# A change to a kernel

A Trainium2 kernel in Tile. Each change is traced through the code before it is run; then its result is given, and at the end why.

## The inputs

From the reference program:

~~~python
D_MODEL = 1024
BATCH = 1
SEQ = 512
DEPTH = 2
MEM_LEN = 256
MLA_HEADS = 6
MLA_NOPE = 64
MLA_ROPE = 32
MLA_V = 64
MLA_Q_RANK = 256
MLA_KV_RANK = 128
ROPE_THETA = 10000.0
DIFF_HEADS = 6
DIFF_HD = 32
MOBA_HEADS = 4
MOBA_HD = 64
MOBA_BLOCK = 256
MOBA_TOPK = 3
MOBA_Q_CHUNK = 32
Q_BLOCK = 128
CROSS_HEADS = 4
CROSS_HD = D_MODEL // CROSS_HEADS
D_FF = 4 * D_MODEL
EPS = 1e-6
NEG = -1e30
N_ALIBI = DIFF_HEADS + MOBA_HEADS
C_Q = MLA_Q_RANK
C_KV = MLA_KV_RANK
C_KR = MLA_ROPE
C_DIFF = DIFF_HEADS * 2 * DIFF_HD
C_MOBA = MOBA_HEADS * MOBA_HD
D_IN = C_Q + C_KV + C_KR + 3 * C_DIFF + 3 * C_MOBA
D_MIX = MLA_HEADS * MLA_V + DIFF_HEADS * 2 * DIFF_HD + MOBA_HEADS * MOBA_HD
kernel_name = "hymba_style_mla_diff_moba_trunk"
_drawn_inputs = setup_inputs
def setup_inputs(seed: int = 0) -> dict:
    key = jax.random.key(seed)
    k = jax.random.split(key, 24)
    L = DEPTH
    f32 = jnp.float32
    nrm = lambda kk, shape, scale: jax.random.normal(kk, shape, f32) * scale
    gain = lambda kk, shape: 1.0 + 0.02 * jax.random.normal(kk, shape, f32)
    offset = jax.random.randint(k[2], (BATCH, 1), 0, 1024, dtype=jnp.int32)
    positions = offset + jnp.arange(SEQ, dtype=jnp.int32)[None, :]
    return {
        "x": nrm(k[0], (BATCH, SEQ, D_MODEL), 1.0),
        "mem": nrm(k[1], (BATCH, MEM_LEN, D_MODEL), 1.0),
        "positions": positions,
        "attn_norm": gain(k[3], (L, D_MODEL)),
        "w_in": nrm(k[4], (L, D_MODEL, D_IN), D_MODEL ** -0.5),
        "mla_q_norm": gain(k[5], (L, MLA_Q_RANK)),
        "mla_w_uq": nrm(k[6], (L, MLA_Q_RANK, MLA_HEADS * (MLA_NOPE + MLA_ROPE)), MLA_Q_RANK ** -0.5),
        "mla_kv_norm": gain(k[7], (L, MLA_KV_RANK)),
        "mla_w_ukv": nrm(k[8], (L, MLA_KV_RANK, MLA_HEADS * (MLA_NOPE + MLA_V)), MLA_KV_RANK ** -0.5),
        "diff_lambda_q1": nrm(k[9], (L, DIFF_HD), 0.1),
        "diff_lambda_k1": nrm(k[10], (L, DIFF_HD), 0.1),
        "diff_lambda_q2": nrm(k[11], (L, DIFF_HD), 0.1),
        "diff_lambda_k2": nrm(k[12], (L, DIFF_HD), 0.1),
        "diff_sub_norm": gain(k[13], (L, 2 * DIFF_HD)),
        "w_out": nrm(k[14], (L, D_MIX, D_MODEL), D_MIX ** -0.5),
        "cross_norm": gain(k[15], (L, D_MODEL)),
        "mem_norm": gain(k[16], (L, D_MODEL)),
        "cross_wq": nrm(k[17], (L, D_MODEL, D_MODEL), D_MODEL ** -0.5),
        "cross_wkv": nrm(k[18], (L, D_MODEL, 2 * D_MODEL), D_MODEL ** -0.5),
        "cross_wo": nrm(k[19], (L, D_MODEL, D_MODEL), D_MODEL ** -0.5),
        "mlp_norm": gain(k[20], (L, D_MODEL)),
        "mlp_w1": nrm(k[21], (L, D_MODEL, D_FF), D_MODEL ** -0.5),
        "mlp_w2": nrm(k[22], (L, D_FF, D_MODEL), D_FF ** -0.5),
        "final_norm": gain(k[23], (D_MODEL,)),
    }
def setup_inputs(seed=0):
    import zlib
    import numpy as np
    out = dict(_drawn_inputs(seed))
    spreads = {}
    factors = {'attn_norm': 3.059,
     'mla_q_norm': 8.0,
     'mla_kv_norm': 8.0,
     'diff_lambda_q1': 4.641,
     'diff_lambda_k1': 8.0,
     'diff_sub_norm': 5.104,
     'cross_norm': 8.0,
     'mem_norm': 8.0,
     'final_norm': 2.873}
    for name, (base, spread) in spreads.items():
        noise = np.random.default_rng([zlib.crc32(name.encode()), seed]).standard_normal(out[name].shape)
        drawn = base * np.exp(spread * noise) if base else spread * noise
        out[name] = __import__('jax').numpy.asarray(drawn.astype(out[name].dtype))
    for name, factor in factors.items():
        out[name] = (out[name] * factor).astype(out[name].dtype)
    return out
~~~

## The kernel

This version passes the check below. Parts that the changes do not touch are left out, as marked.

~~~python
import math
import numpy as np
import concourse.bass as bass
import concourse.tile as tile
from concourse import mybir
from concourse.masks import make_identity
F32 = mybir.dt.float32
F32R = mybir.dt.float32r
I32 = mybir.dt.int32
AF = mybir.ActivationFunctionType
ALU = mybir.AluOpType
P = 128
D = 1024
KT = 8
S = 512
NQ = 4
MEM = 256
L = 2
MLA_H = 6
DIFF_H = 6
MOBA_H = 4
EPS = 1e-6
MASK = -1e30
FAR = -2.56e32
TOP = 3.0e38
N_ALIBI = DIFF_H + MOBA_H
SLOPES = [float(np.float32(2.0 ** (-8.0 * (h + 1) / N_ALIBI))) for h in range(N_ALIBI)]
KEY_COL = [0, 512, 896, 1152, 1280]
# ... lines 29 to 34 left out
MAGIC = 12582912.0
class Filler:
    def __init__(self):
        self.todo = []
        self.over = {None}
    def add(self, name, steps, after=None):
        self.todo.append((name, steps, after))
    def step(self):
        try:
            return next(self.todo[0][1])
        except StopIteration:
            self.todo.pop(0)
            return 0
    def run(self, time):
        busy = False
        while self.todo and self.todo[0][2] in self.over and time > 0:
            time -= self.step()
            busy = True
        return busy
    def drain(self, name=None):
        while any(n == name for n, _, _ in self.todo) if name else self.todo:
            assert self.todo[0][2] in self.over
            self.step()
class Norm:
    def __init__(self):
        self.waiting = []
    def then(self, call):
        if self.waiting is None:
            call()
        else:
            self.waiting.append(call)
class Trunk:
    def __init__(self, nc, tc, pools, a, out):
        self.nc, self.tc, self.a, self.out = nc, tc, a, out
        self.const, self.sb, self.ps = pools
        self.n = 0
        self.label = "x"
        self.wcount = 0
        self.last_pe = None
        self.hooks = []
        self.fast_sums = False
    def name(self, s):
        self.n += 1
        return f"{s}_{self.label}_{self.n}"
    def pair(self, tag):
        return self.sb.tile([P, 2, S], F32R, tag=tag, name=self.name(tag), bufs=self.bufs[tag])
    def tmp(self):
        return self.sb.tile([P, S], F32, tag="tmp", name=self.name("tmp"), bufs=self.bufs["tmp"])
    def small(self, w):
        tag = "small" if w <= 8 else "tmp"
        w0 = 8 if w <= 8 else S
        return self.sb.tile([P, w0], F32, tag=tag, name=self.name("small"), bufs=self.bufs[tag])[:, :w]
    def psum(self, tag):
        return self.ps.tile([P, S], F32, tag=tag, name=self.name(tag), bufs=self.pbufs[tag])
    def split(self, hi, lo, x, gain=None):
        nc = self.nc
        if gain is None:
            nc.scalar.copy(hi, x)
            nc.vector.tensor_tensor(lo, x, hi.bitcast(F32), ALU.subtract)
        else:
            nc.scalar.activation(hi, x, AF.Copy, scale=gain)
            nc.vector.scalar_tensor_tensor(lo, x, gain, hi.bitcast(F32), ALU.mult, ALU.subtract)
    def weights(self, src):
        nc = self.nc
        n = src.shape[1]
        with self.tc.high_priority(offset=self.whp):
            raw = self.sb.tile([P, S], F32, tag="raw", name=self.name("raw"), bufs=self.bufs["raw"])[:, :n]
            nc.sync.dma_start(raw, src)
            w = self.pair("w")[:, :, :n]
            nc.scalar.copy(w[:, 0, :], raw)
            self.wcount += 1
            eng = nc.gpsimd if self.pool_lo(self.wcount) else nc.vector
            eng.tensor_tensor(w[:, 1, :], raw, w[:, 0, :].bitcast(F32), ALU.subtract)
        return w
    def pool_lo(self, n):
        return n % 2 == 0
    def in_order(self, ins, hold=True):
        if self.last_pe is not None and (hold and self.level >= 1 or self.level == 2):
            self.tc.add_manual_dep(ins.ins, self.last_pe,
                                   mybir.DependencyInfo(mybir.DependencyClass.NoSync, mybir.DependencyReason.DATA),
                                   reason="program order")
        self.last_pe = ins.ins.name
    def mm(self, out, lhs, rhs, start, stop, hold=True):
        self.in_order(self.nc.tensor.matmul(out, lhs, rhs, start=start, stop=stop), hold)
    def transpose(self, out, x):
        self.in_order(self.nc.tensor.transpose(out, x, self.ident))
    def mm3(self, out, lhs, rhs, first, last):
        mm = self.mm
        mm(out, lhs[0], rhs[0], start=first, stop=False, hold=False)
        mm(out, lhs[0], rhs[1], start=False, stop=False, hold=False)
        mm(out, lhs[1], rhs[0], start=False, stop=last, hold=False)
    def proj_steps(self, src, x, n=S, order=range(KT)):
        o = self.psum("mm")
        ws = {}
        for j, k in enumerate(order):
            if k // 4 not in ws:
                g = k // 4
                ws[g] = self.weights(src[:, g * S:(g + 1) * S])
            w = ws[k // 4]
            ks = slice(k % 4 * P, (k % 4 + 1) * P)
            self.mm3(o[:, :n], (w[:, 0, ks], w[:, 1, ks]), x(k), j == 0, j == KT - 1)
            self.tick(n / S)
            yield 3 * n / 2.4
        return o
    def proj(self, src, x, n=S, order=range(KT)):
        return self.run_all(self.proj_steps(src, x, n, order))
    def after(self, ticks, call):
        self.hooks.append([ticks, call])
    def tick(self, n=1):
        for h in self.hooks:
            h[0] -= n
        while any(h[0] <= 0 for h in self.hooks):
            h = next(h for h in self.hooks if h[0] <= 0)
            self.hooks.remove(h)
            h[1]()
    def flush(self):
        while self.hooks:
            self.tick(min(h[0] for h in self.hooks))
    @staticmethod
    def run_all(steps):
        while True:
            try:
                next(steps)
            except StopIteration as e:
                return e.value
    def rsqrt(self, out, x, cols):
        nc = self.nc
        y = self.small(cols)
        nc.gpsimd.tensor_tensor(y, x, self.mhalf[:, :cols], ALU.pow)
        z = self.small(cols)
        nc.vector.tensor_tensor(z, y, y, ALU.mult)
        nc.vector.tensor_tensor(z, z, x, ALU.mult)
        nc.vector.tensor_scalar(z, z, -0.5, 1.5, ALU.mult, ALU.add)
        nc.vector.tensor_tensor(out, y, z, ALU.mult)
    def column_sums(self, sq, ones, ntok, w):
        o = self.psum("t")
        for j in range(ntok):
            self.mm(o[:, j * w:(j + 1) * w], sq[:, j * P:(j + 1) * P], ones, True, True)
        return o
    def row_bcast(self, col, ntok, heads=1, tag="t"):
        o = self.psum(tag)
        if heads > 1:
            w = self.tmp()
            g = ntok * heads
            self.nc.vector.tensor_copy(w.rearrange("p (g d) -> p g d", g=g),
                                       col[:, :g].unsqueeze(2).to_broadcast([P, g, P // heads]))
        for j in range(ntok):
            if heads == 1:
                src = col[:, j:j + 1].to_broadcast([P, P])
            else:
                src = w[:, j * P:(j + 1) * P]
            self.transpose(o[:, j * P:(j + 1) * P], src)
        return o
    def rms_cols(self, sq, ntok, width, bufs):
        ms = self.column_sums(sq, self.ones2, ntok, 2)
        v = self.small(NQ)
        self.nc.vector.tensor_scalar(v[:, :ntok], ms[:, :2 * ntok:2], 1.0 / width, EPS, ALU.mult, ALU.add)
        r = self.sb.tile([P, NQ], F32, tag=f"rcol{bufs}", name=self.name("rcol"), bufs=bufs)
        self.rsqrt(r[:, :ntok], v[:, :ntok], ntok)
        return r
    def norm(self, sq, ntok, bufs):
        n = Norm()
        def columns():
            n.col = self.rms_cols(sq, ntok, D, bufs)
            self.after(self.chain, rows)
        def rows():
            b = self.row_bcast(n.col, ntok)
            w = ntok * P
            n.rows = self.sb.tile([P, w], F32, tag=f"rows{bufs}", name=self.name("rows"), bufs=bufs)
            self.nc.scalar.copy(n.rows, b[:, :w])
            for call in n.waiting:
                call()
            n.waiting = None
        self.after(3, columns)
        return n
    def sum_squares_start(self):
        self.sq = None
    def sum_squares_add(self, x, last):
        nc = self.nc
        s = self.tmp()
        n = x.shape[1]
        nc.scalar.activation(s[:, :n], x, AF.Square)
        if self.sq is not None:
            eng = nc.vector if last or self.fast_sums else nc.gpsimd
            eng.tensor_tensor(s[:, :n], s[:, :n], self.sq[:, :n], ALU.add)
        self.sq = s
    def norm_input(self, k, gain, tag="A"):
        p = self.pair(tag)
        x = self.h[k]
        self.split(p[:, 0, :], p[:, 1, :], x, gain[:, k:k + 1])
        self.sum_squares_add(x, k == KT - 1)
        return p
    def setup(self):
        nc, a, const = self.nc, self.a, self.const
        self.h = []
        for k in range(KT):
            t = const.tile([P, S], F32, name=f"h{k}")
            nc.scalar.dma_start(t, a["xT"][k])
            self.h.append(t)
        self.ident = const.tile([P, P], F32, name="ident")
        make_identity(nc, self.ident)
        self.ones2 = const.tile([P, 2], F32, name="ones2")
        nc.vector.memset(self.ones2, 1.0)
        self.halves = const.tile([P, 2], F32, name="halves")
        nc.vector.memset(self.halves, 0.0)
        nc.vector.memset(self.halves[0:64, 0:1], 1.0)
        nc.vector.memset(self.halves[64:128, 1:2], 1.0)
        self.mhalf = const.tile([P, 8], F32, name="mhalf")
        nc.vector.memset(self.mhalf, -0.5)
        self.gains = {}
        for name, w in (("g_attn", L * KT), ("g_q", L * 2), ("g_kv", L), ("g_sub", L), ("g_cross", L * KT),
                        ("g_mem", L * KT), ("g_mlp", L * KT), ("g_final", KT)):
            t = const.tile([P, w], F32, name=name)
            nc.gpsimd.dma_start(t, a[name])
            self.gains[name] = t
        for l in range(L):
            li = 0.8 - 0.6 * math.exp(-0.3 * l)
            g = self.gains["g_sub"][:, l:l + 1]
            nc.vector.tensor_scalar_mul(g, g, 1.0 - li)
        self.qscale = const.tile([P, 5], F32, name="qscale")
        for t in range(5):
            for e in range(2):
                h = 2 * t + e
                d = 32 if t < 3 else 64
                nc.vector.memset(self.qscale[64 * e:64 * e + 64, t:t + 1], d ** -0.5 / SLOPES[h])
    def setup_lambda(self):
# ... lines 261 to 270 left out
        self.neg_lam = const.tile([P, L], F32, name="neg_lam")
# ... lines 272 to 276 left out
    def setup_rotary(self):
        nc, const = self.nc, self.const
        pc = self.pos_col = const.tile([P, NQ], I32, name="pos_col")
        nc.gpsimd.dma_start(pc, self.a["pos_col"])
        inv = const.tile([P, 16], F32, name="inv")
        for j in range(16):
            nc.gpsimd.memset(inv[:, j:j + 1], INV[j])
        pf = const.tile([P, NQ], F32, name="pos_f")
# ... lines 285 to 291 left out
        high, low = self.small(64), self.small(64)
        nc.vector.tensor_scalar(high, turns, 1.0 / 2048.0, MAGIC, ALU.mult, ALU.add)
        nc.vector.tensor_scalar(high, high, MAGIC, 2048.0, ALU.subtract, ALU.mult)
        nc.vector.tensor_tensor(low, turns, high, ALU.subtract)
        r = ang
        for c in (PI2_1, PI2_2, PI2_3):
            for part in (high, low):
                r2 = self.small(64)
                nc.vector.scalar_tensor_tensor(r2, part, -c, r, ALU.mult, ALU.add)
                r = r2
        again = self.small(64)
        nc.vector.tensor_scalar(again, r, 1.0 / (2 * math.pi), MAGIC, ALU.mult, ALU.add)
        nc.vector.tensor_scalar_sub(again, again, MAGIC)
        for c in (PI2_1, PI2_2, PI2_3):
            r2 = self.small(64)
            nc.vector.scalar_tensor_tensor(r2, again, -c, r, ALU.mult, ALU.add)
            r = r2
        rc = self.small(64)
        nc.vector.tensor_scalar(rc, r, math.pi, -math.pi, ALU.min, ALU.max)
        sin, cos, ab = self.small(64), self.small(64), self.small(64)
        nc.scalar.activation(sin, rc, AF.Sin)
        nc.vector.scalar_tensor_tensor(ab, rc, -1.0, rc, ALU.mult, ALU.min)
        nc.vector.tensor_scalar_add(ab, ab, math.pi / 2)
        nc.scalar.activation(cos, ab, AF.Sin)
        nsin = self.small(64)
        nc.vector.tensor_scalar_mul(nsin, sin, -1.0)
        def v(t):
            return t.rearrange("p (i f) -> p i f", f=16)
        def table(name, groups, scale):
            t = self.tmp().rearrange("p (i c) -> p i c", c=P)
            for j, src in enumerate(groups):
                dst = t[:, :, 16 * j:16 * j + 16]
                if src is None:
                    nc.vector.memset(dst, scale)
                else:
                    nc.vector.tensor_scalar_mul(dst, v(src), scale)
            def turn():
                o = self.psum("t")
                for i in range(NQ):
                    self.transpose(o[:, i * P:(i + 1) * P], t[:, i, :])
                nc.scalar.copy(res, o)
            res = const.tile([P, S], F32, name=name)
            self.after(12, turn)
            return res
        rope = [cos, cos, nsin, sin]
        one = [None] * 4
        sc = 96.0 ** -0.5
        self.tab_q = table("tab_q", one + rope, sc)
        self.tab_k = table("tab_k", [nsin, sin, nsin, sin, cos, cos, cos, cos], 1.0)
    def setup_distances(self):
        nc, a, const = self.nc, self.a, self.const
        pc = self.pos_col
        tri = const.tile([P, S], F32, name="causal")
        nc.gpsimd.memset(tri, 0.0)
        nc.gpsimd.affine_select(tri[:, S - P:], tri[:, S - P:], [[-1, P]], ALU.is_ge, MASK, base=0,
                                channel_multiplier=1)
        self.causal = tri
        pr = self.sb.tile([P, S], I32, tag="tmp", name="pos_row", bufs=self.bufs["tmp"])
        nc.gpsimd.dma_start(pr, a["pos_row"].to_broadcast([P, S]))
        parts = []
        for src, w, kind in ((pr, S, "row"), (pc, NQ, "col")):
            got = []
            for op, arg in ((ALU.arith_shift_right, 12), (ALU.bitwise_and, 4095)):
                if kind == "row":
                    i = self.sb.tile([P, S], I32, tag="tmp", name=self.name("pi"), bufs=self.bufs["tmp"])
                    f = self.tmp()
                else:
                    i = const.tile([P, NQ], I32, name=self.name("pi"))
                    f = const.tile([P, NQ], F32, name=self.name("pf"))
                nc.vector.tensor_single_scalar(i, src, arg, op)
                nc.vector.tensor_copy(f, i)
                got.append(f)
            parts.append(got)
        (rh, rl), (ch, cl) = parts
        self.dneg = []
        for i in range(NQ):
            n = (i + 1) * P
            d = const.tile([P, n], F32, name=f"dneg{i}")
            t = self.tmp()
            nc.vector.tensor_scalar(t[:, :n], rh[:, :n], ch[:, i:i + 1], 4096.0, ALU.subtract, ALU.mult)
            u = self.tmp()
            nc.vector.scalar_tensor_tensor(u[:, :n], rl[:, :n], cl[:, i:i + 1], t[:, :n], ALU.subtract, ALU.add)
            nc.vector.scalar_tensor_tensor(d, u[:, :n], -1.0, u[:, :n], ALU.mult, ALU.min)
            nc.gpsimd.affine_select(d[:, n - P:], d[:, n - P:], [[-1, P]], ALU.is_ge, FAR, base=0,
                                    channel_multiplier=1)
            self.dneg.append(d)
    def evict_values(self, ps):
        nc = self.nc
        v = self.pair("B").rearrange("p a s -> p (a s)").rearrange("p (t j d) -> p t j d", j=4, d=64)
        src = ps.rearrange("p (t e d) -> p t e d", e=2, d=64)
        hi, lo = v[:, :, 0::3, :], v[:, :, 1:3, :]
        nc.scalar.copy(hi, src)
        nc.vector.tensor_tensor(lo, src, hi.bitcast(F32), ALU.subtract)
        return v
    def scores(self, i, q, k, bias, slope):
        nc = self.nc
        n = (i + 1) * P
        s = self.psum("s")
        qs = slice(i * P, (i + 1) * P)
        self.mm3(s[:, :n], (q(0, qs), q(1, qs)), (k(0, slice(0, n)), k(1, slice(0, n))), True, True)
        t = self.tmp()
        st = self.small(2)
        nc.vector.tensor_tensor_reduce(out=t[:, :n], in0=s[:, :n], in1=bias, scale=-slope, scalar=TOP,
                                       op0=ALU.add, op1=ALU.min, accum_out=st[:, 0:1])
        nc.scalar.activation(t[:, :n], t[:, :n], AF.Exp, bias=st[:, 0:1], scale=-1.0, accum_out=st[:, 1:2])
        return t, st[:, 1:2]
# ... lines 398 to 413 left out
    def prob_tile(self):
        return self.sb.tile([P, 2, KEY_COL[NQ]], F32R, tag="pt", name=self.name("pt"), bufs=self.bufs["pt"])
    def mix(self, v, e, pt, o):
        nc = self.nc
        ps = self.psum("o")
        for j in range(NQ):
            lhs = v()[:, j, 2 * e:2 * e + 2, :].rearrange("p a d -> p (a d)")
            for part in range(2):
                self.mm(ps[:, j * P:], lhs, pt[:, part, KEY_COL[j]:KEY_COL[j + 1]], j == 0 and part == 0,
                        j == NQ - 1 and part == 1)
        mine, other = (slice(0, 64), slice(64, 128)) if e == 0 else (slice(64, 128), slice(0, 64))
        t = self.tmp()
        nc.scalar.copy(t[mine, :], ps[other, :])
        nc.vector.tensor_tensor(o[mine, :], ps[mine, :], t[mine, :], ALU.add)
    def finish_pair(self, o):
        p = self.pair("B")
        self.split(p[:, 0, :], p[:, 1, :], o)
        return p
    def head_units(self, maps, bias, slope, v, e, o, mixed, done=None):
        nc = self.nc
        st = {}
        def start(i):
            n = (i + 1) * P
            got = [self.scores(i, q, k, bias(i), slope) for q, k in maps]
            t, sm = got[0]
            if len(maps) == 1:
                r = self.small(1)
                nc.vector.reciprocal(r, sm)
                nc.vector.tensor_scalar_mul(t[:, :n], t[:, :n], r)
            else:
                t2, s2 = got[1]
                nc.vector.scalar_tensor_tensor(t[:, :n], t2[:, :n], mixed(i, sm, s2), t[:, :n], ALU.mult, ALU.add)
            st[i] = t
        def finish(i):
            if i == 0:
                st["pt"] = self.prob_tile()
            self.transpose_probs(i, st[i], st["pt"])
        def tail():
            self.mix(v, e, st["pt"], o())
            if done is not None:
                done()
        return [(lambda i=i: start(i), lambda i=i: finish(i), tail if i == NQ - 1 else None) for i in range(NQ)]
    def pipeline(self, units, fill, fill_time):
        started, tails = [], []
        for u in units + [None] * (self.skew + 1):
            late = tails
            tails = []
            if u is not None:
                u[0]()
                started.append(u)
            if not fill.run(fill_time):
                self.tick(2)
            if len(started) > self.skew or (u is None and started):
                _, finish, tail = started.pop(0)
                finish()
                if tail is not None:
                    tails.append(tail)
            for t in late:
                t()
        for t in tails:
            t()
    def mixer(self, l):
        nc, a = self.nc, self.a
        hn = self.hn
        outs = [None] * KT
        fill = Filler()
        def x(k):
            return hn[k][:, 0, :], hn[k][:, 1, :]
        def latent_steps(srcs, gain, width):
            cs = []
            sq = None
            for j, src in enumerate(srcs):
                ps = yield from self.proj_steps(src, x)
                c = self.tmp()
                nc.scalar.copy(c, ps)
                s = self.tmp()
                nc.scalar.activation(s, c, AF.Square)
                if sq is not None:
                    nc.vector.tensor_tensor(s, s, sq, ALU.add)
                sq = s
                cs.append(c)
            res = [None] * len(cs)
            def columns():
                ms = self.column_sums(sq, self.ones2, NQ, 2)
                v, f = self.small(NQ), self.small(NQ)
                nc.vector.tensor_tensor(v, self.hnorm.col, self.hnorm.col, ALU.mult)
                nc.vector.scalar_tensor_tensor(v, v, 1.0 / width, ms[:, :2 * NQ:2], ALU.mult, ALU.mult)
                nc.vector.tensor_scalar_add(v, v, EPS)
                self.rsqrt(f, v, NQ)
                nc.vector.tensor_tensor(f, f, self.hnorm.col, ALU.mult)
                self.after(self.chain, lambda: rows(f))
            def rows(f):
                b = self.row_bcast(f, NQ)
                for j, c in enumerate(cs):
                    nc.vector.scalar_tensor_tensor(c, c, gain[:, j:j + 1], b, ALU.mult, ALU.mult)
                    res[j] = self.pair("B")
                    self.split(res[j][:, 0, :], res[j][:, 1, :], c)
            self.after(2, lambda: self.hnorm.then(columns))
            return res
        def kv_steps():
            self.ckv = yield from latent_steps([a["w_in"][l, 0]], self.gains["g_kv"][:, l:l + 1], 128)
            ps = yield from self.proj_steps(a["w_in"][l, 1], x)
            t, u = self.tmp(), self.tmp()
            nc.vector.tensor_tensor(t[64:128], ps[64:128], self.tab_k[64:128], ALU.mult)
            nc.vector.tensor_tensor(u[64:128], ps[0:64], self.tab_k[0:64], ALU.mult)
            nc.vector.tensor_tensor(t[64:128], t[64:128], u[64:128], ALU.add)
            self.keys = []
            def keys():
                nc.vector.tensor_tensor(t[64:128], t[64:128], self.hnorm.rows[64:128], ALU.mult)
                for j in range(4):
                    kt = self.pair("B")
                    self.split(kt[64:128, 0, :], kt[64:128, 1, :], t[64:128])
                    self.keys.append(kt)
            self.hnorm.then(keys)
        def cq_steps():
            self.cq = yield from latent_steps([a["w_in"][l, 2], a["w_in"][l, 3]],
                                              self.gains["g_q"][:, 2 * l:2 * l + 2], 256)
        def mla_steps(p, got):
            while None in self.ckv + self.cq or not self.keys:
                self.tick()
            (ckv,), cq = self.ckv, self.cq
            ws = [self.weights(a["w_mla"][l, p, :, :4 * P]), self.weights(a["w_mla"][l, p, :, 4 * P:])]
            def wb(j):
                js = slice(j % 4 * P, (j % 4 + 1) * P)
                return ws[j // 4][:, 0, js], ws[j // 4][:, 1, js]
            ps = self.psum("mm")
            for i in range(NQ):
                isl = slice(i * P, (i + 1) * P)
                self.mm3(ps[:, isl], (ckv[:, 0, isl], ckv[:, 1, isl]), wb(5), True, True)
            got["v"] = self.evict_values(ps)
            self.tick(2)
            yield 1300
            ps = self.psum("mm")
            self.mm3(ps, wb(4), (ckv[:, 0, :], ckv[:, 1, :]), True, True)
            got["k"] = self.keys[2 * (p % 2):2 * (p % 2) + 2]
            for e, k in enumerate(got["k"]):
                self.split(k[0:64, 0, :], k[0:64, 1, :], ps[64 * e:64 * e + 64, :])
# ... lines 551 to 553 left out
            for e in range(2):
                ps = self.psum("mm")
                for j in range(2):
                    self.mm3(ps, wb(2 * e + j), (cq[j][:, 0, :], cq[j][:, 1, :]), j == 0, j == 1)
# ... lines 558 to 564 left out
        def mla_units(p, got):
            units = []
            oo = {}
            def o():
                if "o" not in oo:
                    oo["o"] = self.tmp()
                return oo["o"]
            def done():
                outs[p] = self.finish_pair(o())
            for e in range(2):
                def q(part, c, e=e):
                    return got["q"][e][:, part, c]
                def k(part, c, e=e):
                    return got["k"][e][:, part, c]
                units += self.head_units([(q, k)], lambda i: self.causal[:, S - (i + 1) * P:], 1.0,
                                         lambda: got["v"], e, o, None, done if e else None)
            return units
        def qk_steps(j, got, name, col=None):
            ps = yield from self.proj_steps(a["w_in"][l, j], x)
            def evict():
                t = self.tmp()
                if col is None:
                    nc.vector.tensor_tensor(t, ps, self.hnorm.rows, ALU.mult)
                else:
                    nc.vector.scalar_tensor_tensor(t, ps, self.qscale[:, col:col + 1], self.hnorm.rows, ALU.mult, ALU.mult)
                p = self.pair("B")
                self.split(p[:, 0, :], p[:, 1, :], t)
                got[name] = p
            self.hnorm.then(evict)
        def pair_steps(p, got):
            yield from qk_steps(5 + 3 * p, got, "q", p)
            yield from qk_steps(6 + 3 * p, got, "k")
            ps = yield from self.proj_steps(a["w_in"][l, 4 + 3 * p], x)
            def evict():
                t = self.tmp()
                nc.vector.tensor_tensor(t, ps, self.hnorm.rows, ALU.mult)
                self.after(2, lambda: turn(t))
            def turn(t):
                vt = self.psum("t")
                for i in range(NQ):
                    self.transpose(vt[:, i * P:(i + 1) * P], t[:, i * P:(i + 1) * P])
                got["v"] = self.evict_values(vt)
            self.hnorm.then(evict)
        def pair_units(p, got):
            units = []
            oo = {}
            diff = p < 3
            d = 32 if diff else 64
            def o():
                if "o" not in oo:
                    oo["o"] = self.tmp()
                return oo["o"]
            def part_of(name, g):
                return lambda part, c: got[name][d * g:d * g + d, part, c]
            def r1():
                if "r1" not in oo:
                    oo["r1"] = self.sb.tile([P, 2 * NQ], F32, tag="r1", name=self.name("r1"), bufs=2)
                return oo["r1"]
            def mixed(e):
                def factor(i, s1, s2):
                    r = self.small(2)
                    nc.vector.reciprocal(r[:, 0:1], s2)
                    nc.vector.scalar_tensor_tensor(r[:, 1:2], r[:, 0:1], self.neg_lam[:, l:l + 1], s1, ALU.mult, ALU.mult)
                    nc.vector.reciprocal(r1()[:, 2 * i + e:2 * i + e + 1], s1)
                    return r[:, 1:2]
                return factor
            def done_diff():
                ot, r = o(), r1()
                sq = self.tmp()
                nc.scalar.activation(sq, ot, AF.Square)
                def columns():
                    ms = self.column_sums(sq, self.halves, NQ, 2)
                    vv, f = self.small(8), self.small(8)
                    nc.vector.tensor_tensor(vv, r, r, ALU.mult)
                    nc.vector.scalar_tensor_tensor(vv, vv, 1.0 / 64, ms[:, :8], ALU.mult, ALU.mult)
                    nc.vector.tensor_scalar_add(vv, vv, EPS)
                    self.rsqrt(f, vv, 8)
                    nc.vector.tensor_tensor(f, f, r, ALU.mult)
                    self.after(self.chain, lambda: scale(f))
                def scale(f):
                    fb = self.row_bcast(f, NQ, 2)
                    nc.vector.scalar_tensor_tensor(ot, ot, self.gains["g_sub"][:, l:l + 1], fb, ALU.mult, ALU.mult)
                    outs[3 + p] = self.finish_pair(ot)
                self.after(3, columns)
            def done():
                outs[3 + p] = self.finish_pair(o())
            for e in range(2):
                h = 2 * p + e
                if diff:
                    maps = [(part_of("q", 2 * e + m), part_of("k", 2 * e + m)) for m in range(2)]
                else:
                    maps = [(part_of("q", e), part_of("k", e))]
                last = (done_diff if diff else done) if e else None
                units += self.head_units(maps, lambda i: self.dneg[i], SLOPES[h], lambda: got["v"], e, o,
                                         mixed(e) if diff else None, last)
            return units
        got = {n: {} for n in "d0 d1 d2 m0 m1 m2 o0 o1".split()}
        steps = {"kv": kv_steps, "cq": cq_steps}
        units = {}
        for p in range(3):
            steps[f"d{p}"] = lambda p=p: pair_steps(p, got[f"d{p}"])
            steps[f"m{p}"] = lambda p=p: mla_steps(p, got[f"m{p}"])
            units[f"d{p}"], units[f"m{p}"] = pair_units(p, got[f"d{p}"]), mla_units(p, got[f"m{p}"])
        for p in range(2):
            steps[f"o{p}"] = lambda p=p: pair_steps(3 + p, got[f"o{p}"])
            units[f"o{p}"] = pair_units(3 + p, got[f"o{p}"])
        for n in self.fill_order.split():
            fill.add(n, steps[n](), "m0" if n == "m2" else None)
        fill.add("mem", self.cross_memory_steps(l))
        seq = []
        for n in self.unit_order.split():
            first = True
            for start, finish, tail in units[n]:
                if first:
                    start = lambda n=n, start=start: (fill.drain(n), start())
                    first = False
                seq.append((start, finish, tail))
            start, finish, tail = seq[-1]
            seq[-1] = (lambda n=n, start=start: (start(), fill.over.add(n))), finish, tail
        self.pipeline(seq, fill, self.fill_time)
        fill.drain()
        self.flush()
        return outs
    def add_to_h(self, m, ps):
        nc = self.nc
        nc.vector.tensor_tensor(self.h[m], ps, self.h[m], ALU.add)
    def output(self, w, outs, gain, order=range(KT)):
        self.sum_squares_start()
        hn = []
        for m in range(KT):
            ps = self.proj(w[m], lambda k: (outs[k][:, 0, :], outs[k][:, 1, :]), S, order)
            self.add_to_h(m, ps)
            hn.append(self.norm_input(m, gain))
        self.hn = hn
        self.hnorm = self.norm(self.sq, NQ, 2)
    def cross_memory_steps(self, l):
        nc, a = self.nc, self.a
        mem = []
        self.sum_squares_start()
        for j in range(4):
            raw = self.sb.tile([P, S], F32, tag="raw", name=self.name("mem"), bufs=self.bufs["raw"])
            nc.sync.dma_start(raw, a["memT"][j])
            p = self.pair("A").rearrange("p a (k m) -> p a k m", m=MEM)
            for i in range(2):
                k = 2 * j + i
                src = raw[:, i * MEM:(i + 1) * MEM]
                self.split(p[:, 0, i, :], p[:, 1, i, :], src, self.gains["g_mem"][:, l * KT + k:l * KT + k + 1])
                if l == 0:
                    self.sum_squares_add(src, True)
                mem.append((p[:, 0, i, :], p[:, 1, i, :]))
            yield 0
        if l == 0:
            self.mem_norm = self.norm(self.sq, 2, 1)
        norm = self.mem_norm
        keys, vals = [], [[None, None], [None, None]]
        for m in range(0, KT, 2):
            p = self.pair("B").rearrange("p a (k m) -> p a k m", m=MEM)
            for i in range(2):
                ps = yield from self.proj_steps(a["w_ck"][l, m + i], lambda k: mem[k], MEM)
                def evict(p=p, i=i, ps=ps):
                    t = self.tmp()
                    nc.vector.tensor_tensor(t[:, :MEM], ps[:, :MEM], norm.rows, ALU.mult)
                    self.split(p[:, 0, i, :], p[:, 1, i, :], t[:, :MEM])
                norm.then(evict)
                keys.append((p[:, 0, i, :], p[:, 1, i, :]))
        for c in range(4):
            ws = [self.weights(a["w_cv"][l, 4 * c + g]) for g in range(4)]
            for t in range(2):
                if c % 2 == 0:
# ... lines 734 to 752 left out
        def q_steps(h):
            for m in (2 * h, 2 * h + 1):
                ps = yield from self.proj_steps(a["w_cq"][l, m], lambda k: (hn[k][:, 0, :], hn[k][:, 1, :]))
                def evict(m=m, ps=ps):
                    t = self.tmp()
                    nc.vector.scalar_tensor_tensor(t, ps, 1.0 / 16.0, self.hnorm.rows, ALU.mult, ALU.mult)
                    q = qs[m] = self.pair("B")
                    self.split(q[:, 0, :], q[:, 1, :], t)
                self.hnorm.then(evict)
# ... lines 762 to 771 left out
    def cross_units(self, h, qs, outs):
        nc = self.nc
        st = {}
        def start(g):
            q = qs[2 * h], qs[2 * h + 1]
            s = self.psum("s")
            for i in range(2):
                ts = slice((2 * g + i) * P, (2 * g + i + 1) * P)
                for d in range(2):
                    self.mm3(s[:, i * MEM:(i + 1) * MEM], (q[d][:, 0, ts], q[d][:, 1, ts]), self.ckeys[2 * h + d],
                             d == 0, d == 1)
            nm, sm, r = self.small(2), self.small(2), self.small(2)
            nc.vector.tensor_reduce(nm, s.rearrange("p (i m) -> p i m", m=MEM), mybir.AxisListType.X, ALU.max,
                                    negate=True)
            e = st[g] = self.tmp()
            for i in range(2):
                ms = slice(i * MEM, (i + 1) * MEM)
                nc.scalar.activation(e[:, ms], s[:, ms], AF.Exp, bias=nm[:, i:i + 1], scale=1.0,
                                     accum_out=sm[:, i:i + 1])
            nc.vector.reciprocal(r, sm)
            for i in range(2):
                ms = slice(i * MEM, (i + 1) * MEM)
                nc.vector.tensor_scalar_mul(e[:, ms], e[:, ms], r[:, i:i + 1])
        def finish(g):
            if g == 0:
                st["pt"] = self.prob_tile()
            e, pt = st[g], st["pt"]
            o = self.psum("t")
            for i in range(2):
                for t in range(2):
                    self.transpose(o[:, (2 * t + i) * P:(2 * t + i + 1) * P],
                                   e[:, i * MEM + t * P:i * MEM + (t + 1) * P])
            ov = o.rearrange("p (t q) -> p t q", t=2)
            hi, lo = (pt[:, part, :2 * S].rearrange("p (t q) -> p t q", t=2)[:, :, g * 256:(g + 1) * 256]
                      for part in range(2))
            nc.scalar.copy(hi, ov)
            nc.vector.tensor_tensor(lo, ov, hi.bitcast(F32), ALU.subtract)
        def tail():
            pt = st["pt"]
            for d in range(2):
                ps = self.psum("o")
                cs = slice((h % 2) * 256 + d * P, (h % 2) * 256 + (d + 1) * P)
                for t in range(2):
                    v = self.cvals[t][h // 2]
                    self.mm3(ps, (v[:, 0, cs], v[:, 1, cs]),
                             (pt[:, 0, t * S:(t + 1) * S], pt[:, 1, t * S:(t + 1) * S]), t == 0, t == 1)
                p = outs[2 * h + d] = self.pair("B")
                self.split(p[:, 0, :], p[:, 1, :], ps)
        return [(lambda: start(0), lambda: finish(0), None), (lambda: start(1), lambda: finish(1), tail)]
    def mlp(self, l, gain):
        nc, a = self.nc, self.a
        hn = self.hn
        def up(c):
            acts = {}
            for m in range(KT):
                ps = self.proj(a["w1"][l, c * KT + m], lambda k: (hn[k][:, 0, :], hn[k][:, 1, :]))
                def evict(m=m, ps=ps):
                    t = self.tmp()
                    nc.vector.scalar_tensor_tensor(t, ps, 0.0, self.hnorm.rows, ALU.max, ALU.mult)
                    s = self.tmp()
                    nc.scalar.activation(s, t, AF.Square)
                    p = acts[m] = self.pair("B")
                    self.split(p[:, 0, :], p[:, 1, :], s)
                self.hnorm.then(evict)
            return acts
        def down(c, acts):
            last = c == 3
            if last:
                self.sum_squares_start()
                self.hn = []
            for m in range(KT):
                ps = self.proj(a["w2"][l, c, m], lambda k: (acts[k][:, 0, :], acts[k][:, 1, :]))
                self.add_to_h(m, ps)
                if last:
                    if gain is None:
                        self.sum_squares_add(self.h[m], m == KT - 1)
                    else:
                        self.hn.append(self.norm_input(m, gain))
        acts = up(0)
        for c in range(4):
            nxt = up(c + 1) if c < 3 else None
            down(c, acts)
            acts = nxt
        self.hnorm = self.norm(self.sq, NQ, 2)
    def run(self):
        nc = self.nc
        self.bufs = {"A": 8, "B": 19, "tmp": 10, "small": 40, "raw": 4, "w": 4,
                     "pt": 2}
        self.fill_order = "d0 cq kv m0 d1 m1 d2 m2 o0 o1"
        self.unit_order = "d0 m0 d1 m1 d2 m2 o0 o1"
        self.skew = 2
        self.fill_time = 1800
        self.cross_fill_time = 5000
        self.chain = 7
        self.level = 1
        self.whp = 0
        self.pbufs = {"mm": 3, "s": 2, "t": 2, "o": 1}
        self.setup()
        g = self.gains
        self.sum_squares_start()
        self.fast_sums = True
        self.hn = [self.norm_input(k, g["g_attn"][:, :KT]) for k in range(KT)]
        self.fast_sums = False
        self.hnorm = self.norm(self.sq, NQ, 2)
        self.after(7, self.setup_rotary)
        self.after(9, self.setup_distances)
        self.after(12, self.setup_lambda)
        for l in range(L):
            gs = slice(l * KT, (l + 1) * KT)
            outs = self.mixer(l)
            self.output(self.a["w_out"][l], outs, g["g_cross"][:, gs], (3, 0, 4, 1, 5, 2, 6, 7))
            outs = self.cross(l)
            self.output(self.a["w_co"][l], outs, g["g_mlp"][:, gs])
            self.mlp(l, g["g_attn"][:, (l + 1) * KT:(l + 2) * KT] if l + 1 < L else None)
        self.flush()
        for k in range(KT):
            t = self.tmp()
            nc.vector.scalar_tensor_tensor(t, self.h[k], g["g_final"][:, k:k + 1], self.hnorm.rows, ALU.mult, ALU.mult)
            nc.sync.dma_start(self.out[k], t)
INV = [float(v) for v in np.array(
# ... lines 892 to 897 left out
    def tiles(w):
        k, m = w.shape
        return np.ascontiguousarray(
            w.reshape(k // P, P, m // P, P).transpose(2, 1, 0, 3).reshape(m // P, P, k))
    def cols(w, n):
        return np.ascontiguousarray(w.reshape(L, n, P).transpose(2, 0, 1).reshape(P, L * n))
# ... lines 904 to 925 left out
    a["w_in"] = np.stack([tiles(f["w_in"][l][:, order]) for l in range(L)])
# ... lines 927 to 942 left out
    def per_layer(w):
        return np.stack([tiles(w[l]) for l in range(L)])
# ... lines 945 to 952 left out
def build(nc, tc, a, out):
    with tc.tile_pool(name="const", bufs=1) as const, tc.tile_pool(name="sb", bufs=1) as sb, \
            tc.tile_pool(name="ps", bufs=1, space=bass.MemoryType.PSUM) as ps:
        Trunk(nc, tc, (const, sb, ps), a, out).run()
def kernel(**inputs):
# ... lines 958 to 961 left out
    a = {k: nc.dram_tensor(k, v.shape, mybir.dt.from_np(v.dtype), kind="ExternalInput").ap()
         for k, v in arrays.items()}
    out = nc.dram_tensor("outT", (KT, P, S), F32, kind="ExternalOutput").ap()
# ... lines 965 to 970 left out
~~~

## The check

Each version is built for the chip and then run in the instruction-level simulator with its race detector on. The run must end, and the outputs must be finite and agree with the reference within bounds. A version can fail by a data race, a semaphore race, a deadlock, NaN or inf, wrong values, a read of memory that it has not written, or a refusal by the build. The simulator fills memory that was never written with NaN and refuses most reads of bytes that still belong to an earlier tile. Tile gives a tile its slot at its first write; tiles of one tag take their slots in the order in which the code first writes them, while other ready work may be reordered; a deadlock over slots is found when the kernel is built. The race detector takes semaphore waits and drains, with what follows from them, as order. Queue order serves between TensorE's matmuls and transposes, except in the row-tile case below; on another engine it does not order a compute instruction's write after an earlier compute instruction's read, whatever the distance. It also counts as data races, when nothing orders them, two engines on one PSUM bank and 32-partition quadrant, reads included; two matmuls from different row tiles of one tiling mode into one bank and quadrant; and two Pool instructions in which different Q7 cores both read or both write the same 16 partitions, the cores being counted from each operand's start partition. A wait on an engine's compute instruction covers its earlier compute instructions. Most reads of SBUF or PSUM bytes last written under another tensor's name are refused, padding included.

## Change 1, to the kernel above

~~~diff
--- before.py
+++ after.py
@@ -72,6 +72,7 @@
         self.wcount = 0
         self.last_pe = None
         self.hooks = []
+        self.ahead = []
         self.fast_sums = False
     def name(self, s):
         self.n += 1
@@ -97,7 +98,9 @@
     def weights(self, src):
         nc = self.nc
         n = src.shape[1]
-        with self.tc.high_priority(offset=self.whp):
+        if self.ahead:
+            return self.ahead.pop(0)
+        if True:
             raw = self.sb.tile([P, S], F32, tag="raw", name=self.name("raw"), bufs=self.bufs["raw"])[:, :n]
             nc.sync.dma_start(raw, src)
             w = self.pair("w")[:, :, :n]
@@ -106,6 +109,8 @@
             eng = nc.gpsimd if self.pool_lo(self.wcount) else nc.vector
             eng.tensor_tensor(w[:, 1, :], raw, w[:, 0, :].bitcast(F32), ALU.subtract)
         return w
+    def fetch_first(self, src, n):
+        self.ahead = [self.weights(src[:, j * S:(j + 1) * S]) for j in range(n)]
     def pool_lo(self, n):
         return n % 2 == 0
     def in_order(self, ins, hold=True):
@@ -171,19 +176,11 @@
         for j in range(ntok):
             self.mm(o[:, j * w:(j + 1) * w], sq[:, j * P:(j + 1) * P], ones, True, True)
         return o
-    def row_bcast(self, col, ntok, heads=1, tag="t"):
-        o = self.psum(tag)
-        if heads > 1:
-            w = self.tmp()
-            g = ntok * heads
-            self.nc.vector.tensor_copy(w.rearrange("p (g d) -> p g d", g=g),
-                                       col[:, :g].unsqueeze(2).to_broadcast([P, g, P // heads]))
+    def row_bcast(self, col, ntok):
+        o = self.psum("t")
         for j in range(ntok):
-            if heads == 1:
-                src = col[:, j:j + 1].to_broadcast([P, P])
-            else:
-                src = w[:, j * P:(j + 1) * P]
-            self.transpose(o[:, j * P:(j + 1) * P], src)
+            js = slice(j * P, (j + 1) * P)
+            self.transpose(o[:, js], col[:, js] if col.shape[1] > NQ else col[:, j:j + 1].to_broadcast([P, P]))
         return o
     def rms_cols(self, sq, ntok, width, bufs):
         ms = self.column_sums(sq, self.ones2, ntok, 2)
@@ -455,9 +452,9 @@
         return [(lambda i=i: start(i), lambda i=i: finish(i), tail if i == NQ - 1 else None) for i in range(NQ)]
     def pipeline(self, units, fill, fill_time):
         started, tails = [], []
-        for u in units + [None] * (self.skew + 1):
-            late = tails
-            tails = []
+        for u in units + [None] * (self.skew + self.tail_skew):
+            late = [t for n, t in tails if n <= 0]
+            tails = [(n - 1, t) for n, t in tails if n > 0]
             if u is not None:
                 u[0]()
                 started.append(u)
@@ -467,10 +464,10 @@
                 _, finish, tail = started.pop(0)
                 finish()
                 if tail is not None:
-                    tails.append(tail)
+                    tails.append((self.tail_skew - 1, tail))
             for t in late:
                 t()
-        for t in tails:
+        for _, t in tails:
             t()
     def mixer(self, l):
         nc, a = self.nc, self.a
@@ -598,7 +595,7 @@
             def evict():
                 t = self.tmp()
                 nc.vector.tensor_tensor(t, ps, self.hnorm.rows, ALU.mult)
-                self.after(2, lambda: turn(t))
+                self.after(3, lambda: turn(t))
             def turn(t):
                 vt = self.psum("t")
                 for i in range(NQ):
@@ -640,9 +637,12 @@
                     nc.vector.tensor_scalar_add(vv, vv, EPS)
                     self.rsqrt(f, vv, 8)
                     nc.vector.tensor_tensor(f, f, r, ALU.mult)
-                    self.after(self.chain, lambda: scale(f))
-                def scale(f):
-                    fb = self.row_bcast(f, NQ, 2)
+                    w = self.tmp()
+                    nc.vector.tensor_copy(w.rearrange("p (g d) -> p g d", d=64),
+                                          f.unsqueeze(2).to_broadcast([P, 2 * NQ, 64]))
+                    self.after(self.chain, lambda: scale(w))
+                def scale(w):
+                    fb = self.row_bcast(w, NQ)
                     nc.vector.scalar_tensor_tensor(ot, ot, self.gains["g_sub"][:, l:l + 1], fb, ALU.mult, ALU.mult)
                     outs[3 + p] = self.finish_pair(ot)
                 self.after(3, columns)
@@ -702,7 +702,7 @@
         mem = []
         self.sum_squares_start()
         for j in range(4):
-            raw = self.sb.tile([P, S], F32, tag="raw", name=self.name("mem"), bufs=self.bufs["raw"])
+            raw = self.tmp()
             nc.sync.dma_start(raw, a["memT"][j])
             p = self.pair("A").rearrange("p a (k m) -> p a k m", m=MEM)
             for i in range(2):
@@ -857,15 +857,17 @@
         nc = self.nc
         self.bufs = {"A": 8, "B": 19, "tmp": 10, "small": 40, "raw": 4, "w": 4,
                      "pt": 2}
-        self.fill_order = "d0 cq kv m0 d1 m1 d2 m2 o0 o1"
+        self.fill_order = "kv cq d0 m0 d1 m1 d2 m2 o0 o1"
         self.unit_order = "d0 m0 d1 m1 d2 m2 o0 o1"
         self.skew = 2
         self.fill_time = 1800
         self.cross_fill_time = 5000
-        self.chain = 7
+        self.chain = 8
+        self.tail_skew = 2
         self.level = 1
         self.whp = 0
         self.pbufs = {"mm": 3, "s": 2, "t": 2, "o": 1}
+        self.fetch_first(self.a["w_in"][0, 0], 2)
         self.setup()
         g = self.gains
         self.sum_squares_start()
~~~

### Trace

1. The hunks, in order.
   - `self.ahead = []` is new state.
   - `weights` pops from `self.ahead` when it is non-empty. The `high_priority` block becomes `if True:`. Tags "raw" and "w", 4 buffers each.
   - `fetch_first(src, n)` fills `self.ahead`.
   - `row_bcast` loses `heads` and `tag`. It takes either a [P, 512] tile or a [P, 4] column tile. PSUM tag "t".
   - `pipeline` tails carry a count, and the drain length is `skew + tail_skew`.
   - `pair_steps` calls `turn` after 3 ticks instead of 2.
   - `done_diff` builds `w` (tag "tmp") in `columns` and passes it to `scale`.
   - The raw tile of `cross_memory_steps` moves from tag "raw" to tag "tmp".
   - `fill_order` starts "kv cq d0" instead of "d0 cq kv". `chain` goes from 7 to 8, and `tail_skew = 2`.
   - `fetch_first(self.a["w_in"][0, 0], 2)` runs before `setup()`.

2. Does `fetch_first` hand the right weights to the right caller? While the list comprehension runs, `self.ahead` is still `[]`, so both calls build a tile, from columns 0:512 and 512:1024. `setup` and `norm_input` do not call `weights`. The first unit drains "d0", and `todo[0]` is now "kv", whose first projection is `a["w_in"][l, 0]` with l = 0. `proj_steps` asks for g = 0 at k = 0 and g = 1 at k = 4, so the two pops match in order. Two of the four "w" slots are held until then. This closes.

3. `row_bcast` and `w`. `f` is `small(8)[:, :8]`, shape [P, 8]. `f.unsqueeze(2)` broadcast to [P, 8, 64] fills `w` viewed as "p (g d)" with d = 64, all 512 columns. The old view also had g = 8 and d = 64. For j = 0 the transpose takes columns 0:128, which are f[:, 0] and f[:, 1]; for j = 3 it takes columns 384:512, f[:, 6] and f[:, 7]. `w.shape[1]` is 512 > 4, while `n.col` and the latent `f` have 4 columns and take the broadcast branch. No caller passes `heads` or `tag` in the printed lines. The indices agree.

4. Tails. With tail_skew = 2, a tail appended at iteration T holds 1. At T+1 it becomes 0, and at T+2 it is in `late` and runs after that iteration's finish. For N units, the last finish is at iteration N+1 and its tail at N+3, which is the fourth `None`. All tails run.
   Does "pt" (2 slots) overflow? In `head_units` the next head's `prob_tile` comes at T+1 and the one after at T+5, past the tail at T+2. In `cross_units`, with two units per head, they come at T+1 and T+3, and the tail at T+2 precedes the third. At most two are live.

5. `turn` at 3 ticks. `got["v"]` is read through `v()` in `mix`, at the tail. Finishes lag starts by 2 units, and the tail of the first head comes 7 iterations after its first start, at two ticks or a fill run each. The value exists by then.

6. The new `fill_order`. Which tick-scheduled hooks did the old order place before "kv"? In `kv_steps`, right after the second projection, stand
   `nc.vector.tensor_tensor(t[64:128], ps[64:128], self.tab_k[64:128], ALU.mult)` and
   `nc.vector.tensor_tensor(u[64:128], ps[0:64], self.tab_k[0:64], ALU.mult)`.
   These are traced at once, not inside `hnorm.then`. Only `keys` is deferred. So the writer of `tab_k` must be located in ticks.

7. Counting ticks from `run`. `norm` schedules `columns` at 3, and `self.after(7, self.setup_rotary)` counts from zero. The first projection of "kv" ticks once per k, giving ticks 1 to 8.
   - Tick 3: `columns`, which schedules `rows` 8 later, at 11.
   - Tick 7: `setup_rotary`. Its `table` calls allocate `res` in the const pool, schedule `self.after(12, turn)`, and return `res`. The hook is appended after tick 7's decrement, so `turn` fires at 7 + 12 = 19. The only printed write of `res` is `nc.scalar.copy(res, o)` inside `turn`.
   - Tick 8: the first projection ends, and `after(2, ...)` is set for tick 10.
   - Ticks 9 to 16: the second projection, `a["w_in"][l, 1]`. `setup_distances` runs at 9 and `setup_lambda` at 12; neither ticks in its printed lines.
   - After tick 16: the two reads of `self.tab_k` are traced.
   - Tick 19, in the third step of the "cq" projection: `turn` writes `tab_k`.

8. Does anything bring `turn` forward? `flush` is called only at the end of the mixer, of `cross` and of `run`. `rms_cols`, `row_bcast` and `column_sums` do not call `tick`. Before the change, "d0" gave three projections (24 ticks) and "cq" two more (16), so the read came after tick 56, well past 19. With "kv" first the read precedes the write by three ticks. The left-out lines 285 to 291 of `setup_rotary` lie before the tables; the hook itself is printed in full.

9. Can dependency tracking repair the order? Dependencies come from the traced access history. A read traced first has no earlier writer to wait for, and the later copy can only be ordered behind the read. `self.tab_k` does exist as an attribute by tick 7, so Python raises no error. The read takes a const tile that nothing has filled. This fault is on every schedule, since it is in the traced order.

10. The remaining places. `raw = self.tmp()` in `cross_memory_steps` is fully written by its DMA before the splits read it, and it adds at most a short-lived tile to the ten. `w` is held for 8 ticks in the same tag, which adds pressure. No certain slot cycle follows from the printed lines. `tab_q` is used in `mla_steps` (partly left out), which runs only after "kv", "cq" and "d0", past tick 19.

11. Weighing. The weight prefetch, the tail delay, `row_bcast` and the "pt" count hold. The tmp pressure is possible at most. The certain fault is the vector engine's read of `tab_k` after tick 16, when its only write is traced at tick 19. The forecast is a refused read of memory never written. If it were not refused there, NaN would enter the MLA keys; a complaint by the builder about a tile read before its first write is the other lesser possibility.

Verdict before the run: it reads memory that it has not written, or goes out of bounds (chance of passing: 3 in 100).

### Result

The version read memory that it had not written, or went out of bounds.

~~~text
RuntimeError: Attempt to read data for sbuf tensor tab_k_301 (id: 76) accessed memory that's uninitialized
~~~

## Trying a fix

Step 7 found it: `tab_k_301` is the table read after tick 16 and written by `turn` at tick 19. The write must be traced first. Shortening the delay inside `table` does this while keeping "kv" first, as `fetch_first` needs, and mends `tab_q` too.

~~~diff
--- before.py
+++ after.py
@@ -329,5 +329,5 @@
                 nc.scalar.copy(res, o)
             res = const.tile([P, S], F32, name=name)
-            self.after(12, turn)
+            self.after(8, turn)
             return res
         rope = [cos, cos, nsin, sin]
~~~

`setup_rotary` still runs at tick 7, so both `turn` hooks now fire at tick 15, inside the second "kv" projection and before its reads of `tab_k`. The two table tiles of tag "tmp" are released earlier in the trace, and each `turn` takes one of two "t" slots until its copy. A slot cycle is therefore unlikely. The remaining risk is a fault further on that the stopped run hid, such as in the longer tails or the left-out lines. Chance of passing: 88 in 100.

The patched version passed the check.

The run confirms that with both tables' writes at tick 15, ahead of the reads after tick 16, the kernel passes; it was not run on a chip. The patch cures the fault and keeps all of the change. It gives up four ticks of delay before the transposes, and the order still rests on tick counts, with one tick to spare. "mends `tab_q` too" is false: by step 10 `tab_q` was already written before its use.

## Why change 1 failed

The deciding rule is that a tile's write must be traced before its read, since Tile draws dependencies from the accesses in traced order; the refusal of the read is the check's rule, and the tick order comes from the code. Before the change, "d0 cq" ahead of "kv" protected these lines. A chip would be harmed too: the traced order makes it multiply the layer 0 rotary keys by whatever bytes the slot held. That was not run.

The trace in hindsight. The forecast was right. Step 7 decided it, and step 9 adds why tracking cannot mend the order. The old figure recounts as 24 + 16 + 16 = 56, and the tail at N+3 is the fourth `None` of `skew + tail_skew` = 4. Step 10 left the "tmp" pressure open without a count. The patched version keeps the raw tile and `w` in that tag and passes, which settles it for this check. It also keeps the fetch, the tails and `turn` of `pair_steps` at 3 ticks. Steps 7, 8 and 10 touch `setup_lambda`, `setup_rotary` and `mla_steps`, each partly left out, but the cause does not rest on unseen lines.

To carry over. When a change reorders generator steps that share tick-scheduled hooks, count the ticks at which each hook's write is traced and compare them with every read of that tile, whether it stands in the steps or in another hook; an attribute that already exists does not show that its tile has been written.
